# A change to a kernel

A Trainium2 kernel in Tile. Each change is traced through the code before it is run; then its result is given, and at the end why.

## The inputs

From the reference program:

~~~python
D_MODEL = 1024
BATCH = 1
SEQ = 512
DEPTH = 1
GRID_W = 64
CTX_LEN = 256
D_MIX = D_MODEL
RMS_EPS = 1e-6
A_WIDTH = D_MIX // 4
A_HEADS = 4
A_HD = A_WIDTH // A_HEADS
A_CONV = 4
LRU_C = 8.0
A_COLS = 2 * A_WIDTH
B_WIDTH = D_MIX // 4
B_HD = 64
B_HEADS = B_WIDTH // B_HD
DECAY_RANK = 64
ICLR_RANK = 64
GATE_RANK = 64
GN_EPS = 64e-5
B_COLS = 3 * B_WIDTH + DECAY_RANK + ICLR_RANK + GATE_RANK
B_SPLITS = (B_WIDTH, 2 * B_WIDTH, 3 * B_WIDTH, 3 * B_WIDTH + DECAY_RANK,
            3 * B_WIDTH + DECAY_RANK + ICLR_RANK)
C_WIDTH = D_MIX // 2
C_HD = 64
C_HEADS = C_WIDTH // C_HD
WIN_H = 8
WIN_W = 16
C_COLS = 3 * C_WIDTH
IN_COLS = A_COLS + B_COLS + C_COLS
N_EXPERTS = 32
TOP_K = 4
D_FF = D_MODEL
SWIGLU_ALPHA = 1.702
SWIGLU_LIMIT = 7.0
MOE_BLOCK = 128
kernel_name = 'hybrid_lru_rwkv7_natten_moe_dit'
~~~

The reference program's inputs, by name, type and shape:

~~~text
x: float32 [1, 512, 1024]
c: float32 [1, 1024]
ctx: float32 [1, 256, 1024]
c_ctx: float32 [1024]
ada_w: float32 [1, 1024, 6144]
ada_b: float32 [1, 6144]
norm_mix_g: float32 [1, 1024]
norm_ffn_g: float32 [1, 1024]
w_in: float32 [1, 1024, 3008]
w_out: float32 [1, 1024, 1024]
lru_conv_w: float32 [1, 2, 4, 256]
lru_conv_b: float32 [1, 2, 256]
lru_wr: float32 [1, 2, 4, 64, 64]
lru_br: float32 [1, 2, 256]
lru_wi: float32 [1, 2, 4, 64, 64]
lru_bi: float32 [1, 2, 256]
lru_lambda: float32 [1, 2, 256]
rwkv_mu: float32 [1, 2, 960]
rwkv_w0: float32 [1, 2, 256]
rwkv_w2: float32 [1, 2, 64, 256]
rwkv_a0: float32 [1, 2, 256]
rwkv_a2: float32 [1, 2, 64, 256]
rwkv_g2: float32 [1, 64, 256]
rwkv_kk: float32 [1, 256]
rwkv_ka: float32 [1, 256]
rwkv_rk: float32 [1, 4, 64]
rwkv_lnx_g: float32 [1, 256]
rwkv_lnx_b: float32 [1, 256]
na_rpb: float32 [1, 8, 15, 31]
router_w: float32 [1, 1024, 32]
router_b: float32 [1, 32]
moe_w_gu: float32 [1, 32, 1024, 2048]
moe_b_gu: float32 [1, 32, 2048]
moe_w_dn: float32 [1, 32, 1024, 1024]
moe_b_dn: float32 [1, 32, 1024]
final_g: float32 [1024]
~~~

## The kernel

This version passes the check below. Parts that the changes do not touch are left out, as marked.

~~~python
import contextlib
from contextlib import ExitStack
import numpy as np
import concourse.bass as bass
import concourse.tile as tile
from concourse import mybir
from concourse._compat import with_exitstack
from concourse.masks import make_identity
F32 = mybir.dt.float32
F32R = mybir.dt.float32r
BF16 = mybir.dt.bfloat16
I32 = mybir.dt.int32
# ... lines 13 to 16 left out
PSUM = bass.MemoryType.PSUM
DRAM = bass.MemoryType.DRAM
IOA = bass.IndirectOffsetOnAxis
D = 1024
N_TOK = 512
NCX = 256
NL = 512
T = NCX + NL
SEG = ((0, NCX), (NCX, T))
A0, B0, C0 = 0, 512, 1472
CEXP = float(np.exp(-0.5))
PRA = [('c', 8), ('cctx', 8), ('gmix', 8), ('ab', 16)]
PRB = [('convw', 16), ('convb', 4), ('br', 4), ('bi', 4), ('lam', 4), ('mu', 16),
       ('w0', 4), ('a0', 4), ('kk', 2), ('ka', 2), ('rk', 2), ('lnxg', 2), ('lnxb', 2)]
PO = {}
for _l in (PRA, PRB):
    _o = 0
    for _n, _c in _l:
        PO[_n] = _o
        _o += _c
    assert _o <= 128
def drive(gens):
    live = [[g, n, 0.0] for g, n in gens]
    while live:
        for item in list(live):
            item[2] += item[1]
            while item[2] >= 1:
                item[2] -= 1
                try:
                    next(item[0])
                except StopIteration:
                    live.remove(item)
                    break
def chain(a, b, n):
    yield from a
    for _ in range(n):
        next(b, None)
        yield
def idle(n):
# ... lines 56 to 62 stand in the diff
    def pool(self, c, **k):
        return c.enter_context(self.tc.tile_pool(**k))
    def loads(self, ctx, right):
        nc, I, ident = self.nc, self.I, self.ident
        V, S_, P_, G_ = nc.vector, nc.scalar, nc.tensor, nc.gpsimd
        self.mp = mp = self.pool(right, name="mp", bufs=1, side="right")
        self.p0 = p0 = ctx.enter_context(ExitStack())
        self.ps0 = ps0 = self.pool(p0, name="ps0", bufs=2, space=PSUM)
        xs = self.pool(p0, name="xs", bufs=1)
        row = lambda ap: ap.rearrange("(k p) -> k p", p=128)
        flat = lambda ap: ap.rearrange("d (t p) -> (d t) p", p=128)
        pra = xs.tile([128, 128], F32, name="pra")
        prb = xs.tile([128, 128], F32, name="prb")
        V.memset(pra, 0.0)
        V.memset(prb, 0.0)
        def prow(q, t, name, src):
            o = PO[name]
            q.dma_start(t[o:o + src.shape[0], :src.shape[1]], src)
        prow(nc.sync, pra, 'c', row(I['c'][0]))
        prow(nc.sync, pra, 'cctx', row(I['c_ctx']))
        prow(S_, pra, 'gmix', row(I['norm_mix_g'][0]))
        prow(S_, pra, 'ab', row(I['ada_b'][0][0:2048]))
        self.epsc = epsc = mp.tile([128, 2], F32, name="epsc")
        V.memset(epsc[:, 0:1], 1e-6)
        V.memset(epsc[:, 1:2], 64e-5)
        self.x_sb = x_sb = xs.tile([128, 6, D], F32, name="x_sb")
        for i, src in ((0, I['ctx'][0]), (2, I['x'][0][0:256]), (4, I['x'][0][256:512])):
            nc.sync.dma_start(x_sb[:, i:i + 2, :], src.rearrange("(i p) d -> p i d", p=128))
        self.xT = xs.tile([128, 8, T], F32, name="xT")
        self.ht = self.pool(p0, name="ht", bufs=2)
        self.ph = ctx.enter_context(ExitStack())
        self.hp = self.pool(self.ph, name="hp", bufs=1, side="right")
        self.wr = self.pool(self.ph, name="wr", bufs=2, side="right")
        self.psI = self.pool(self.ph, name="psI", bufs=4, space=PSUM, side="right")
# ... lines 97 to 109 left out
        self.dp = self.pool(ctx, name="mdram", bufs=1, space=DRAM)
    def late_loads(self):
        nc, I, prb = self.nc, self.I, self.prb
        G_ = nc.gpsimd
# ... lines 114 to 128 left out
        self.w2a2 = w2a2 = self.mq.tile([128, 2, 256], F32, name="w2a2")
# ... lines 130 to 132 left out
        self.g2 = self.mq.tile([64, 256], F32, name="g2")
        G_.dma_start(self.g2, I['rwkv_g2'][0])
    def constants(self):
        nc, ident, mp, xs = self.nc, self.ident, self.mp, self.xs
        V, G_ = nc.vector, nc.gpsimd
        onesf = xs.tile([128, 128], F32, name="onesf")
        V.memset(onesf, 1.0)
        self.hsel = hsel = self.mq.tile([128, 2], F32, name="hsel")
# ... lines 141 to 143 left out
        self.i2 = i2 = self.mq.tile([128, 64], F32, name="i2")
        V.tensor_copy(i2[0:64, :], ident[0:64, 0:64])
        V.tensor_copy(i2[64:128, :], ident[64:128, 64:128])
        self.onesbd = onesbd = self.mq.tile([128, 128], F32, name="onesbd")
# ... lines 148 to 165 left out
        def own(src, name):
            t = self.mq.tile([128, 64], F32, name=name)
# ... lines 168 to 173 left out
        self.m3 = m3 = self.mq.tile([128, 3, 64], F32, name="m3")
# ... lines 175 to 179 left out
        self.smask = smask = self.mq.tile([128, 256], F32, name="smask")
        G_.memset(smask, 1.0)
        G_.memset(smask.rearrange("p (c t) -> p c t", t=64)[:, :, 0:1], 0.0)
    def first_norm(self, ctx):
        nc, ident, mp, p0, x_sb, epsc = self.nc, self.ident, self.mp, self.p0, self.x_sb, self.epsc
        V, S_, P_, G_ = nc.vector, nc.scalar, nc.tensor, nc.gpsimd
        mm = P_.matmul
        bank = lambda nm: self.ps0.tile([128, 512], F32, tag="b", name=nm)
        pa = mp.tile([128, 40], F32, name="pa")
# ... lines 189 to 191 left out
        V.tensor_copy(pa, b[:, :40])
# ... lines 193 to 195 left out
        S_.activation(sg, pa[:, 0:16], AF.Sigmoid)
        V.tensor_tensor(cond[:, :, 0:2], pa[:, 0:16].rearrange("p (v k) -> p k v", v=2), sg.rearrange("p (v k) -> p k v", v=2), op=ALU.mult)
# ... lines 198 to 206 left out
        parts = ((0, NCX, (0, 1), 1), (NCX, T, (2, 3, 4, 5), 0))
# ... lines 208 to 217 left out
        self.hh = hh = self.hp.tile([128, 8, T], F32R, name="hh")
        self.hl = hl = self.hp.tile([128, 8, T], F32R, name="hl")
        self.ws0 = []
        for hf in range(2):
# ... lines 222 to 232 left out
            V.tensor_tensor(mc.rearrange("p (c h s) v -> p c h s v", c=2, h=2)[:, :, hf], b[:, :256].rearrange("p (s c v) -> p c s v", s=4, c=2)[:, :, :, 0:2],
                            pa[:, 24:40].rearrange("p (c h s) -> p c h s", c=2, h=2)[:, :, hf].unsqueeze(3).to_broadcast([128, 2, 4, 2]), op=ALU.add)
            sl = slice(8 + hf * 4, 12 + hf * 4)
            V.scalar_tensor_tensor(mc[:, sl, :], mc[:, sl, :], 1.0, pa[:, 16 + hf * 4:20 + hf * 4].unsqueeze(2).to_broadcast([128, 4, 2]), op0=ALU.add, op1=ALU.mult)
            for k in range(hf * 4, hf * 4 + 4):
                for a, e, tiles, v in parts:
                    S_.activation(hh[:, k, a:e], xT[:, k, a:e], AF.Identity, scale=mc[:, 8 + k, v:v + 1], bias=mc[:, k, v:v + 1])
                    V.tensor_scalar(xT[:, k, a:e], xT[:, k, a:e], mc[:, 8 + k, v:v + 1], mc[:, k, v:v + 1], op0=ALU.mult, op1=ALU.add)
                V.tensor_tensor(hl[:, k, :], xT[:, k, :], hh[:, k, :], op=ALU.subtract)
                if k < 2:
                    self.ws0.append(self.w_split(self.w_first, k))
        b = bank("b")
        P_.transpose(b[:, :128], self.prb, ident)
        V.tensor_copy(pb, b[:, :128])
        self.hb = hb = mp.tile([128, 16], F32, name="hb")
        self.hbo = {}
        for i, n_ in enumerate(('br', 'bi', 'w0', 'a0')):
            self.hbo[n_] = i * 4
            V.tensor_scalar(hb[:, i * 4:i * 4 + 4], pb[:, PO[n_]:PO[n_] + 4], 0.5, None, op0=ALU.mult)
        self.bias_table(self.xs)
        p0.close()
    def col(self, name, j=0):
        return self.pb[:, PO[name] + j:PO[name] + j + 1]
    def hcol(self, name, j):
        return self.hb[:, self.hbo[name] + j:self.hbo[name] + j + 1]
    def open_projection(self):
        self.sg = self.pool(self.ph, name="sg", bufs=2, side="right")
    def w_load(self, cols):
        nc = self.nc
        w_in = self.I['w_in'][0]
# ... lines 263 to 269 stand in the diff
        nc, wr = self.nc, self.wr
        h = wr.tile([128, 8, 128], F32R, tag="whi", name="whi")
        l = wr.tile([128, 8, 128], F32R, tag="wlo", name="wlo")
        sl = slice(q * 128, (q + 1) * 128)
        if scale is None:
            nc.scalar.copy(h, t[:, :, sl])
            nc.vector.tensor_tensor(l, t[:, :, sl], h, op=ALU.subtract)
        else:
            nc.scalar.activation(h, t[:, :, sl], AF.Copy, scale=scale)
            nc.vector.scalar_tensor_tensor(l, t[:, :, sl], scale, h, op0=ALU.mult, op1=ALU.subtract)
        return h, l
    def banks(self, ctxt):
        bl = self.psI.tile([128, 512], F32, tag="b", name="pl")
        return self.psI.tile([128, 512], F32, tag="b", name="pc") if ctxt else None, bl
    def project(self, w, banks, ks=range(8)):
        mm = self.nc.tensor.matmul
        h, l = w
        bc, bl = banks
        for k in ks:
            for wi, (wt, xs_) in enumerate(((h, (self.hh, self.hl)), (l, (self.hh,)))):
                for xi, xx in enumerate(xs_):
                    first = (k == 0 and wi == 0 and xi == 0)
                    last = (k == 7 and wi == 1)
                    mm(bl, wt[:, k, :], xx[:, k, NCX:T], start=first, stop=last)
                    if bc is not None:
                        mm(bc[:, :NCX], wt[:, k, :], xx[:, k, 0:NCX], start=first, stop=last)
    def projections(self, tasks):
        flat = []
# ... lines 298 to 323 left out
    def lru(self, pL, psL, xa, ga, yA):
        nc, mp = self.nc, self.mp
        V, S_, P_, G_ = nc.vector, nc.scalar, nc.tensor, nc.gpsimd
# ... lines 327 to 331 left out
        S_.activation(e_, e_, AF.Exp, scale=-1.0)
# ... lines 333 to 346 left out
        for ct in range(2):
            qs = pL.tile([128, 2, T], F32, tag="qs", name="qs")
            aa, hx = [], []
            for d in range(2):
                dc = d * 2 + ct
                xc = pL.tile([128, T], F32, tag="xc", name="xc")
# ... lines 353 to 362 left out
                for g_, pn in ((0, 'br'), (1, 'bi')):
                    t = pL.tile([128, T], F32, tag=f"g{g_}{d if g_ == 0 else ''}", name="gt")
# ... lines 365 to 369 left out
                th = pL.tile([128, T], F32, tag="th", name="th")
# ... lines 371 to 373 left out
                sq = pL.tile([128, T], F32, tag="sq", name="sq")
                S_.activation(sq, gt[0], AF.Square)
                V.scalar_tensor_tensor(qs[:, d, :], sq, 1.0, th, op0=ALU.add, op1=ALU.mult)
                h = pL.tile([128, T], F32, tag=f"hx{d}", name="hx")
# ... lines 378 to 383 left out
            for d in range(2):
# ... lines 385 to 389 left out
                else:
                    V.tensor_tensor_scan(out=hsc[:, 0:NCX][:, ::-1], data0=y[:, 0:NCX][:, ::-1], data1=u[:, 0:NCX][:, ::-1], initial=0.0, op0=ALU.mult, op1=ALU.add)
                    V.tensor_tensor_scan(out=hsc[:, NCX:T][:, ::-1], data0=y[:, NCX:T][:, ::-1], data1=u[:, NCX:T][:, ::-1], initial=hsc[:, 0:1], op0=ALU.mult, op1=ALU.add)
# ... lines 393 to 395 left out
            z = pL.tile([128, T], F32, tag="xc", name="z")[:, :NL]
# ... lines 397 to 401 left out
            V.tensor_tensor(hs[0][:, NCX:T], hs[0][:, NCX:T], hs[1][:, NCX:T], op=ALU.add)
            V.scalar_tensor_tensor(yA[:, ct, :], z, 0.5, hs[0][:, NCX:T], op0=ALU.mult, op1=ALU.mult)
            yield
    def keys(self, tp, psE):
        nc, mp = self.nc, self.mp
        V, S_, P_, G_ = nc.vector, nc.scalar, nc.tensor, nc.gpsimd
# ... lines 408 to 410 left out
        for ct in range(2):
            kk = self.kn[:, ct, :]
            V.tensor_scalar(kk, self.kx[:, ct, :], self.col('kk', ct), None, op0=ALU.mult)
            sq = tp.tile([128, T], F32, tag="st", name="sq")
            S_.activation(sq, kk, AF.Square)
            b = psE.tile([128, 512], F32, tag="b", name="n2")
            for i in range(6):
                mm(b[:, i * 2:i * 2 + 2], sq[:, i * 128:(i + 1) * 128], self.hsel, start=True, stop=True)
# ... lines 419 to 422 left out
            nb = tp.tile([128, T], F32, tag="st", name="nb")
# ... lines 424 to 436 left out
    def early(self, g, ep, psE, res):
        nc = self.nc
        V, S_, P_, G_ = nc.vector, nc.scalar, nc.tensor, nc.gpsimd
# ... lines 440 to 445 left out
        def one(d):
            XA = ep.tile([128, 2, 2, 128], F32, tag="XA", name="XA", bufs=4)
            BK = ep.tile([128, 2, 3, 128], F32, tag="BK", name="BK", bufs=4)
            PC = ep.tile([128, 2, 2], F32, tag="PC", name="PC", bufs=4)
            ba = ep.tile([128, 4, 64], F32, tag="ba", name="ba", bufs=4)
            if not lat:
                lo, hi = (g * 128, g * 128 + 128) if d == 0 else (NCX - g * 128 - 128, NCX - g * 128)
            else:
                q = (g - 2) * 128
                lo, hi = (NCX + q, NCX + q + 128) if d == 0 else (T - q - 128, T - q)
# ... lines 456 to 463 left out
            for b, dst, pn in zip(bs, (sgm, ag), ('w0', 'a0')):
                for ct in range(2):
                    bv = b[:, ct * 128:(ct + 1) * 128]
                    bv = bv[:, ::-1] if d else bv
                    S_.activation(dst[:, ct, :], bv, AF.Tanh, scale=0.5, bias=self.hcol(pn, d * 2 + ct))
            yield
            V.tensor_scalar(sgm, sgm, 1.0, None, op0=ALU.add)
            Sc = ep.tile([128, 2, 128], F32, tag="Sc", name="Sc")
            V.tensor_tensor_scan(out=Sc.rearrange("p e t -> p (e t)"), data0=self.smask, data1=sgm.rearrange("p e t -> p (e t)"), initial=0.0, op0=ALU.mult, op1=ALU.add)
            Pt = ep.tile([128, 2, 2, 65], F32, tag="Pt", name="Pt", bufs=2)
            G_.memset(Pt[:, :, :, 0:1], 1.0)
            S_.activation(Pt[:, :, :, 1:65], c64(Sc), AF.Exp, scale=-0.5 * CEXP)
            iP = ep.tile([128, 2, 128], F32, tag="iP", name="iP", bufs=2)
            S_.activation(iP, Sc, AF.Exp, scale=0.5 * CEXP)
            yield
            G_.tensor_copy(PC, Pt[:, :, :, 64])
            V.tensor_tensor(c64(XA[:, :, 0, :]), c64(tv(self.kn)), Pt[:, :, :, 0:64], op=ALU.mult)
            V.scalar_tensor_tensor(sgm, ag, 1.0, tv(self.kn), op0=ALU.add, op1=ALU.mult)
            V.scalar_tensor_tensor(BK[:, :, 0, :], sgm, -0.5, iP, op0=ALU.mult, op1=ALU.mult)
            yield
            bs = [psE.tile([128, 512], F32, tag="b", name="ba") for _ in range(2)]
            for ct in range(2):
                for c in range(2):
                    cs = slice(c * 64, (c + 1) * 64)
                    for h, b in enumerate(bs):
                        r = slice(h * 64, (h + 1) * 64)
                        mm(b[cs, ct * 64:(ct + 1) * 64], BK[r, ct, 0, cs], XA[r, ct, 0, cs], start=True, stop=True)
            for h, b in enumerate(bs):
# ... lines 492 to 498 stand in the diff
                V.tensor_scalar(ag[:, ct, :], ag[:, ct, :], self.kah[:, ct:ct + 1], self.ka1[:, ct:ct + 1], op0=ALU.mult, op1=ALU.add)
            V.tensor_tensor(ag, ag, tv(self.kx), op=ALU.mult)
            V.tensor_tensor(BK[:, :, 1, :], ag, iP, op=ALU.mult)
            if lat:
                kv = rev(self.KS[:, :, lo - NCX:hi - NCX])
                if g < 4:
                    S_.copy(kv, ag)
                else:
                    V.tensor_tensor(kv, kv, ag, op=ALU.add)
                V.tensor_tensor(c64(XA[:, :, 1, :]), c64(tv(self.rx, NCX)), Pt[:, :, :, 1:65], op=ALU.mult)
            res[(g, d)] = dict(XA=XA, BK=BK, PC=PC, ba=ba)
            yield
        a, b_ = one(0), one(1)
        next(a)
        yield
        for _ in range(3):
            next(a)
            next(b_)
            yield
        next(b_)
        nc.sync.dma_start(P, bass.AP(tensor=bad.tensor, offset=bad.offset, ap=[[16 * 65, 64], [64, 16], [1, 16]]))
        next(a)
        yield
        next(b_)
        yield
        for _ in range(WAITP):
            yield
# ... lines 526 to 538 left out
        for d in range(2):
            nc.sync.dma_start(md[d].rearrange("w b f -> b w f"), M[d * 32:(d + 1) * 32].rearrange("b w t j -> b w (t j)"))
            CX = ep.tile([128, 2, 4, 16], F32, tag="CX", name="CX", bufs=4)
            src = bass.AP(tensor=md.tensor, offset=md[d].offset, ap=[[16, 128], [2048, 8], [1, 16]])
# ... lines 543 to 545 left out
    def late(self, g, d, lp, psR, u, st):
        nc, ident = self.nc, self.ident
        V, S_, P_, G_ = nc.vector, nc.scalar, nc.tensor, nc.gpsimd
        mm = P_.matmul
        lat = g >= 2
        XA, BK, PC, ba, CX = u['XA'], u['BK'], u['PC'], u['ba'], u['CX']
# ... lines 552 to 561 left out
        def mask(j, msk):
            G_.tensor_tensor(AM[:, j], ba, msk.unsqueeze(1).to_broadcast([128, 4, 64]), op=ALU.mult)
        def blocks(w, dst):
            G_.tensor_tensor(dst.rearrange("p u (q t) -> p u q t", t=16), CX[:, w].unsqueeze(2).to_broadcast([128, 4, 4, 16]),
# ... lines 566 to 572 left out
        for ct in range(2):
# ... lines 574 to 585 left out
        for ct in range(2):
# ... lines 587 to 624 left out
        for hu, ct, h in units:
# ... lines 626 to 635 left out
        for ct in range(2):
# ... lines 637 to 683 left out
    def finish(self, fp, psR, yB):
        nc, ident = self.nc, self.ident
        V, S_, P_, G_ = nc.vector, nc.scalar, nc.tensor, nc.gpsimd
# ... lines 687 to 693 left out
        for ct in range(2):
# ... lines 695 to 709 left out
        S_.activation(var, var, AF.Sqrt, scale=1.0 / 64, bias=self.epsc[:, 1:2])
# ... lines 711 to 713 left out
        for ct in range(2):
# ... lines 715 to 719 left out
            V.tensor_tensor(q, b, self.vx[:, ct, NCX:T], op=ALU.mult)
# ... lines 721 to 740 left out
        nc.gpsimd.dma_start(rq, self.I['na_rpb'][0].rearrange("h a b -> h (a b)"))
        nc.gpsimd.tensor_copy(rr, rq[:, ::-1])
        nc.gpsimd.dma_start(rpd[16:16 + 3720].rearrange("(h a) -> h a", h=8), rr)
    def masks(self, p):
        nc = self.nc
        V, G_ = nc.vector, nc.gpsimd
        cl = p.tile([128, 1], F32, name="cl")
        cli = p.tile([128, 1], I32, name="cli")
        G_.iota(cl, [[0, 1]], base=0, channel_multiplier=1, allow_small_or_imprecise_dtypes=True)
        V.tensor_copy(cli, cl)
        V.tensor_scalar(cli, cli, 15, None, op0=ALU.bitwise_and)
        V.tensor_copy(cl, cli)
        kc = p.tile([128, 32], F32, name="kc")
        G_.iota(kc, [[1, 32]], base=0, channel_multiplier=0, allow_small_or_imprecise_dtypes=True)
        st = p.tile([128, 1], F32, name="wst")
        dd = p.tile([128, 32], F32, name="wdd")
        self.MK = MK = p.tile([128, 3, 32], F32, name="MK")
        for kind in range(3):
            if kind == 0:
                V.tensor_scalar(st, cl, -8.0, 0.0, op0=ALU.add, op1=ALU.max)
            elif kind == 1:
                V.tensor_copy(st, cl)
            else:
                V.tensor_scalar(st, cl, 8.0, 16.0, op0=ALU.add, op1=ALU.min)
            ge = MK[:, kind, :]
            V.tensor_scalar(dd, kc, st[:, 0:1], None, op0=ALU.subtract)
            V.tensor_scalar(ge, dd, 0.0, None, op0=ALU.is_ge)
# ... lines 768 to 774 stand in the diff
        rpd = self.rpd
# ... lines 776 to 793 stand in the diff
            BM = W['BM', h] = p.tile([128, 3, 256], F32, tag="BM", name="BM")
            for kd_, rel in enumerate((0, -8, -16)):
                o = 264 - (rel + 16)
                sv = bass.AP(tensor=RB.tensor, offset=RB[:, h % 2, o:o + 1].offset, ap=[RB.ap[0], [-8, 4], [-31, 8], [-1, 8]])
                G_.tensor_tensor(BM[:, kd_, :].rearrange("p (a r c) -> p a r c", a=4, r=8), sv,
                                 self.MK[:, kd_, :].rearrange("p (a c) -> p a c", a=4).unsqueeze(2).to_broadcast([128, 4, 8, 8]), op=ALU.add)
        def scores(i):
            h, j = i // 4, i % 4
            hr = slice((h % 2) * 64, (h % 2) * 64 + 64)
            b = psA.tile([128, 512], F32, tag="s", name="s")
            qv = QT[:, h % 2, j * 128:(j + 1) * 128]
            for o, a in ((0, NCX + koff[j]), (256, 0)):
                mm(b[:, o:o + 256], qv, KT[:, h % 2, a:a + 256], start=True, stop=False)
                mm(b[:, o:o + 256], qv[hr], KT[hr, 2, a:a + 256], start=False, stop=True)
            mx = p.tile([128, 8], F32, tag="mx", name="mx")
            pe = p.tile([128, 512], F32, tag="pe", name="pe")
            sw = pe[:, 0:256]
            V.tensor_tensor(sw, b[:, 0:256], W['BM', h][:, kind[j], :], op=ALU.add)
            V.tensor_reduce(mx[:, 0:1], sw, axis=AX.X, op=ALU.max)
            V.tensor_reduce(mx[:, 1:2], b[:, 256:512], axis=AX.X, op=ALU.max)
            V.tensor_scalar(mx[:, 2:3], mx[:, 0:1], mx[:, 1:2], -1.0, op0=ALU.max, op1=ALU.mult)
            S_.activation(sw, sw, AF.Exp, bias=mx[:, 2:3], accum_out=mx[:, 3:4])
            S_.activation(pe[:, 256:512], b[:, 256:512], AF.Exp, bias=mx[:, 2:3], accum_out=mx[:, 4:5])
            W[('pe', i)] = pe, mx
        def norm(i):
            pe, mx = W[('pe', i)]
            V.tensor_tensor(mx[:, 5:6], mx[:, 3:4], mx[:, 4:5], op=ALU.add)
            V.reciprocal(mx[:, 5:6], mx[:, 5:6])
            V.tensor_scalar(pe, pe, mx[:, 5:6], None, op0=ALU.mult)
        def turn(i):
            pe, mx = W.pop(('pe', i))
            b = psA.tile([128, 512], F32, tag="t", name="t")
            for t in range(4):
                P_.transpose(b[:, t * 128:(t + 1) * 128], pe[:, t * 128:(t + 1) * 128], ident)
            pT = p.tile([128, 512], F32, tag="pT", name="pT")
            S_.copy(pT, b)
            W[('pT', i)] = pT
        def values(i):
            h, j = i // 4, i % 4
            ct = h // 2
            pT = W.pop(('pT', i))
            if h % 2 == 0 and j == 0:
                W['o'] = psA.tile([128, 512], F32, tag="o", name="o")
            hs = slice((h % 2) * 64, (h % 2) * 64 + 64)
            vt = vtiles[j] + (0, 1)
            for t in range(4):
                mm(W['o'][hs, j * 128:(j + 1) * 128], VT[:, h % 2, vt[t]], pT[:, t * 128:(t + 1) * 128], start=(t == 0), stop=(t == 3))
            if h % 2 == 1 and j == 3:
                S_.copy(yC[:, ct, :].rearrange("p (r g c) -> p g r c", g=4, c=16), W['o'].rearrange("p (g r c) -> p g r c", g=4, c=16))
        with self.tc.high_priority(offset=300):
            load(0)
            table(0)
        yield
        load_v(0)
        yield
        load(1)
        load_v(1)
        yield
# ... lines 852 to 866 stand in the diff
            if i < 32:
                norm(i)
            if i <= 32:
                yield
    def heads(self, ctx, right, yA, yB, yC, ex):
# ... lines 872 to 877 stand in the diff
        sA = ctx.enter_context(ExitStack())
        q1 = self.pool(sA, name="q1", bufs=1)
        self.wa = q1.tile([128, T], F32, name="wa")
        self.gl = q1.tile([64, NL], F32, name="glo")
        self.kx, self.vx, self.kn = (q1.tile([128, 2, T], F32, name=n) for n in ("kx", "vx", "kn"))
        self.rx, self.KS = (q1.tile([128, 2, NL], F32, name=n) for n in ("rx", "KS"))
        sg = self.sg
        sE = ctx.enter_context(ExitStack())
        sL = ctx.enter_context(ExitStack())
        pL = self.pool(sL, name="pL", bufs=1)
        psL = self.pool(sL, name="psL", bufs=2, space=PSUM)
        I = self.I
        self.bd = bd = pL.tile([128, 2, 2, 2, 128], F32, name="bd")
        G_.memset(bd, 0.0)
        for g_, nm in enumerate(('lru_wr', 'lru_wi')):
            for d in range(2):
                for h in range(2):
                    G_.dma_start(bd[h * 64:(h + 1) * 64, d, g_, :, h * 64:(h + 1) * 64],
                                 I[nm][0][d].rearrange("(t h) i j -> h i t j", h=2)[h])
        xa = [pL.tile([128, T], F32, name=f"xa{q}") for q in range(2)]
        ga = [pL.tile([128, NL], F32, name=f"ga{q}") for q in range(2)]
        def use_xa(q):
            def f(bc, bl):
                S_.copy(xa[q][:, 0:NCX], bc[:, :NCX])
                S_.copy(xa[q][:, NCX:T], bl)
            return True, f
        def use_ga(q):
            return False, lambda bc, bl: S_.copy(ga[q], bl)
        mu = self.pb[:, PO['mu']:PO['mu'] + 16]
        c0t = self.mp.tile([128, 8], F32, name="c0t")
        V.tensor_tensor(c0t, mu[:, 0:8], mu[:, 8:16], op=ALU.add)
        V.tensor_scalar(c0t, c0t, -1.0, 1.0, op0=ALU.mult, op1=ALU.add)
        def shift(out, bnk, j, a, n, P=128):
            S_.activation(out[:P, a:a + n], bnk[:P, :n], AF.Copy, scale=c0t[:P, j:j + 1])
            V.scalar_tensor_tensor(out[:P, a + 1:a + n], bnk[:P, 0:n - 1], mu[:P, j:j + 1], out[:P, a + 1:a + n], op0=ALU.mult, op1=ALU.add)
            V.scalar_tensor_tensor(out[:P, a:a + n - 1], bnk[:P, 1:n], mu[:P, 8 + j:9 + j], out[:P, a:a + n - 1], op0=ALU.mult, op1=ALU.add)
        def use_b(j, t, ctxt=True, P=128):
            def f(bc, bl):
                if ctxt:
                    shift(t, bc, j, 0, NCX, P)
                    shift(t, bl, j, NCX, NL, P)
                else:
                    shift(t, bl, j, 0, NL, P)
# ... lines 921 to 929 stand in the diff
                q, blk = self.qd[ct], 64 * 512
                for w, o_, st_ in ((0, 0, 3), (1, 1, 1)):
                    nc.sync.dma_start(bass.AP(tensor=q.tensor, offset=q.offset + o_ * blk, ap=[[st_ * blk, 2], [512, 64], [1, 512]]), t[:, w, 0:NL].bitcast(F32))
            return False, f, 0.125
        def kv(bc, bl):
            t = sg.tile([128, T], F32, tag="st", name="st")
            S_.copy(t[:, 0:NCX], bc[:, :NCX])
            o, i = grid(t[:, NCX:T], bl, 8)
            S_.copy(o, i)
# ... lines 939 to 945 stand in the diff
                V.tensor_tensor(t[:, 1, 0:NCX], bc[:, :NCX], t[:, 0, 0:NCX], op=ALU.subtract)
                V.tensor_tensor(lo, i, o, op=ALU.subtract)
                nc.sync.dma_start(self.kd[ct].rearrange("w p t -> p w t"), t.bitcast(F32))
            return True, f
        def turn_v(ct, t):
            vt = sg.tile([128, 2, 9, 64], F32, tag="vt", name="vt", bufs=1)
            at = [0, 128] + [NCX + 128 * e for e in range(4)] + [NCX + 64 + 128 * e for e in range(3)]
            for i0, n in ((0, 4), (4, 4), (8, 1)):
                b = self.psI.tile([128, 512], F32, tag="b", name="vT")
                for i in range(n):
                    P_.transpose(b[:, i * 128:(i + 1) * 128], t[:, at[i0 + i]:at[i0 + i] + 128], self.ident)
                V.tensor_copy(vt[:, :, i0:i0 + n, :], b[:, :n * 128].rearrange("p (i h c) -> p h i c", i=n, h=2))
            for h in range(2):
                nc.sync.dma_start(self.vd[ct * 2 + h].rearrange("p (a c) -> p a c", a=9), vt[:, h])
        def use_v(ct):
            def f(bc, bl):
                t = kv(bc, bl)
                self.rest.append(lambda: turn_v(ct, t))
            return True, f
        tasks = [([(A0, 256)], [use_xa(0), use_xa(1)]),
                 ([(A0 + 256, 256)], [use_ga(0), use_ga(1)]),
                 ([(B0 + 256, 256)], [use_b(2, self.kx[:, 0]), use_b(3, self.kx[:, 1])]),
                 ([(B0 + 768, 192), (C0, 64)], [use_b(6, self.wa), use_b(7, self.gl, False, 64)]),
                 ([(B0 + 512, 256)], [use_b(4, self.vx[:, 0]), use_b(5, self.vx[:, 1])]),
                 ([(B0, 256)], [use_b(0, self.rx[:, 0], False), use_b(1, self.rx[:, 1], False)])]
        for p_ in range(2):
            tasks.append(([(C0 + 1024 + p_ * 256, 256)], [use_v(p_ * 2), use_v(p_ * 2 + 1)]))
# ... lines 973 to 983 left out
            for _ in range(3):
                if next(lru, 'end') == 'end':
                    done = True
                    break
            if not done:
                next(proj)
                np_ += 1
        self.np_ = np_
        sL.close()
        psE = psR = self.pool(sA, name="psE", bufs=4, space=PSUM)
        while np_ < 10:
            next(proj)
            np_ += 1
        ep = self.pool(sE, name="ep", bufs=1)
        self.sq = self.pool(self.ph, name="sq", bufs=1, side="right")
        res = {}
        def begin():
            yield from self.keys(sg, psE)
            yield from self.early(0, ep, psE, res)
        beg, ear = begin(), self.early(1, ep, psE, res)
        drive([(proj, 1), (chain(beg, ear, 4), 2)])
        self.ph.close()
        l1 = self.pool(sE, name="l1", bufs=1)
        self.YD = yB
        sts = []
        for d in range(2):
            st = dict(n=0, S=[l1.tile([128, 2, 64], F32, name=f"S{d}{i}") for i in range(2)], G=[l1.tile([128, 2, 64], F32, name=f"G{d}{i}") for i in range(2)])
# ... lines 1011 to 1026 stand in the diff
                live = [self.late(g, d, lp, psR, res.pop((g, d)), sts[d]) for d in range(2)] + [nxt]
                while live:
                    for x in list(live):
                        if next(x, 'end') == 'end':
                            live.remove(x)
                        else:
                            yield
        mod = self.modulations(aw2, psM, ex)
# ... lines 1035 to 1048 stand in the diff
        wo = {}
        def load(p, c_, hf):
            wo[c_, hf] = p.tile([128, 4, 512], F32, name=f"wo{c_}{hf}")
            nc.sync.dma_start(wo[c_, hf], wv[c_, hf])
        load(self.pool(right, name="wa", bufs=1, side="right"), 1, 0)
        psO = self.pool(right, name="psO", bufs=4, space=PSUM, side="right")
        sP.close()
        wb = self.pool(right, name="wb", bufs=1, side="right")
        load(wb, 0, 0)
        self.out = ych, wo, psO, [psO.tile([128, 512], F32, tag="o", name="o") for _ in range(4)]
        banks = self.out[3]
        def ahead():
            for k in (4, 5, 6, 7, 0, 1):
                for i in range(4):
                    P_.matmul(banks[i], ych[k][:, i * 128:(i + 1) * 128], wo[k // 4, 0][:, k % 4], start=(k == 4), stop=False)
                    yield
        drive([(self.finish(self.pool(sP, name="fp", bufs=1), psR, yB), 1), (ahead(), 4)])
        for c_ in range(2):
            load(wb, c_, 1)
        sP.close()
        sE.close()
        sA.close()
    def modulations(self, p, ps, ex):
        nc, I = self.nc, self.I
        V, G_ = nc.vector, nc.gpsimd
        mr = self.mr
        G_.memset(mr, 0.0)
        nc.gpsimd.dma_start(mr[0:128:32, 0:2, :], I['ada_b'][0][2048:6144].rearrange("(r j f) -> j r f", r=2, j=4))
# ... lines 1077 to 1093 left out
        yield from ex.biases(lambda: p.tile([128, 1024], F32, tag="aw", name="aw"))
    def output(self, right, yA, yB, yC, ex, ep):
        nc, I, ident = self.nc, self.I, self.ident
        V, S_, P_, G_ = nc.vector, nc.scalar, nc.tensor, nc.gpsimd
        mm = P_.matmul
        ych, wo, psO, banks = self.out
        op_ = self.pool(right, name="op", bufs=1, side="right")
        ps = self.pool(right, name="psT", bufs=2, space=PSUM, side="right")
        mods = [op_.tile([128, D], F32, name=f"mod{m}") for m in (2, 3, 4)] + [ex.mod5b]
# ... lines 1103 to 1105 left out
        ex.open_router(right, ep)
# ... lines 1107 to 1109 left out
        self.wl = {s: ex.load_w(s - NR) for s in SEQ_POS[:NS]}
# ... lines 1111 to 1170 left out
                ex.logits(xT, lgs[i - 1], range(4, 8))
                choose(i - 1)
                finish(i - 1)
            turn(xms[i], 0)
            lgs.append(bank())
            product(b, i, 1, range(5, 7), 0)
            ex.logits(xT, lgs[i], range(4))
            product(b, i, 1, range(7, 8), -1)
            residual(b, i, 1)
            scaled(i, 1)
            if i == 3:
                turn(xms[3], 1)
                ex.logits(xT, lgs[3], range(4, 8))
            nc.scalar.dma_start(ex.acc[i * 128:(i + 1) * 128], x[i])
            square(i, 1)
            scale(i)
        choose(3)
        finish(3)
        scr = x[0]
        ex.route(ep, lambda nm: psO.tile([128, 512], F32, tag="o", name=nm), lambda nm: ps.tile([128, 512], F32, tag="t", name=nm),
                 scr[:, :256].bitcast(BF16).rearrange("p (a b) -> p a b", a=4), scr[:, 512:].rearrange("p (a b c) -> p a b c", a=4, b=4), x[1])
NE = 32
FF = 1024
NS = 1
NR = NE - NS
NI = 64
CAPS = [192, 192, 160] + [128] * 4 + [96] * 9 + [64] * 13 + [32] * 2 + [128] * NS
# ... lines 1198 to 1204 stand in the diff
    r = PARTS.get(CAPS[s], (CAPS[s],))
    return [(n, sum(r[:i])) for i, n in enumerate(r)]
def tiles(n):
    return 1 if n > 64 else 128 // n
COLS = {}
for _T in (1, 2, 4):
    for _s in range(NE):
        for _x, (_n, _b) in enumerate(parts_of(_s)):
            if tiles(_n) == _T:
                COLS[_s, _x] = len(COLS)
NCOL = len(COLS)
OVER = 128 * NCOL
def span(T_):
    c = [COLS[s, x] for s in range(NE) for x, (n, b) in enumerate(parts_of(s)) if tiles(n) == T_]
    return min(c), max(c) + 1
class Experts:
    def __init__(self, tc, I, ident):
        self.tc, self.I, self.ident, self.nc = tc, I, ident, tc.nc
        self.w_gu, self.b_gu, self.w_dn, self.b_dn = (I[n][0] for n in ('moe_w_gu', 'moe_b_gu', 'moe_w_dn', 'moe_b_dn'))
    def constants(self, cp, zp, dp):
        nc = self.nc
        V, G_ = nc.vector, nc.gpsimd
        self.iota = cp.tile([128, NE], F32, name="iota")
        G_.iota(self.iota, [[1, NE]], base=0, channel_multiplier=0, allow_small_or_imprecise_dtypes=True)
        pf = cp.tile([128, 1], F32, name="pf")
        G_.iota(pf, [[0, 1]], base=0, channel_multiplier=1, allow_small_or_imprecise_dtypes=True)
        self.tok = cp.tile([128, 4], F32, name="tokid")
        G_.iota(self.tok, [[128, 4]], base=0, channel_multiplier=1, allow_small_or_imprecise_dtypes=True)
        self.pe = cp.tile([128, 1], F32, name="pe")
        iota1 = zp.tile([128, 128], F32, name="iota1")
        G_.iota(iota1, [[1, 128]], base=1, channel_multiplier=0, allow_small_or_imprecise_dtypes=True)
        self.pat = cp.tile([128, 128], BF16, name="iota128")
        V.tensor_copy(self.pat, iota1)
        self.second = n = CAPS[SEQ_POS[1]]
# ... lines 1239 to 1249 left out
        G_.affine_select(self.ub, self.onesb, pattern=[[1, 128]], compare_op=ALU.is_gt, fill=0.0, base=0, channel_multiplier=-1)
# ... lines 1251 to 1294 left out
    def open_ring(self, c):
        self.pools, self.turn = [(c.enter_context(self.tc.tile_pool(name="m_w", bufs=WA)), WA)], 0
        self.gp = c.enter_context(self.tc.tile_pool(name="m_g", bufs=1))
    def widen_ring(self, c):
        self.pools.append((c.enter_context(self.tc.tile_pool(name="m_w2", bufs=WB - WA)), WB - WA))
# ... lines 1300 to 1302 left out
    def load_w(self, e, after=None, last=False):
        nc = self.nc
        fixed = isinstance(e, int)
        wg = self.w_gu[e] if fixed else self.w_gu[bass.ds(e, 1)].rearrange("o d f -> (o d) f")
        wd = self.w_dn[e] if fixed else self.w_dn[bass.ds(e, 1)].rearrange("o d f -> (o d) f")
# ... lines 1308 to 1329 left out
        S_, G_ = nc.scalar, nc.gpsimd
# ... lines 1331 to 1353 left out
    def open_router(self, c, ep):
        nc = self.nc
        G_ = nc.gpsimd
# ... lines 1357 to 1364 left out
        tp = self.tp = c.enter_context(self.tc.tile_pool(name="m_r", bufs=1, side="right"))
# ... lines 1366 to 1392 left out
    def route(self, ep, bank, bank2, scr, od, more):
        nc, tc, tp = self.nc, self.tc, self.tp
        V, S_, P_, G_ = nc.vector, nc.scalar, nc.tensor, nc.gpsimd
# ... lines 1396 to 1414 left out
        V.scalar_tensor_tensor(key, cnt, float(NE), self.desc, op0=ALU.mult, op1=ALU.add)
# ... lines 1416 to 1443 left out
        V.tensor_scalar(one, iota[:, :NE], self.order[:, SEQ_POS[1]:SEQ_POS[1] + 1], None, op0=ALU.is_equal)
# ... lines 1445 to 1525 left out
        G_ = nc.gpsimd
# ... lines 1527 to 1563 left out
    def open_groups(self, c):
        pool = lambda **k: c.enter_context(self.tc.tile_pool(**k))
        self.sl = pool(name="m_l", bufs=1)
        self.sp = pool(name="m_s", bufs=1)
        self.pa = pool(name="m_pa", bufs=6, space=PSUM)
# ... lines 1569 to 1638 left out
    def group(self, subs, wts, pick, X):
        nc, sp, pt, ident, mod5b, b3 = self.nc, self.sp, self.pt, self.ident, self.mod5b, self.b3
        V, mm = nc.vector, nc.tensor.matmul
        bank = lambda nm: self.pa.tile([128, 512], F32, tag="b", name=nm)
# ... lines 1643 to 1762 left out
    def run(self, wl, ep):
        nc, tc = self.nc, self.tc
        s0 = SEQ_POS[0]
        X = self.turned([(128, None, None, None)], [self.rows])
        banks = lambda i, second: sum((2 if n > 64 else 1) if second else 4 // tiles(n) for n, b in parts_of(SEQ_POS[i]))
        e = None
        subs2, R = self.groups_of(SEQ_POS[1]), [self.rows2]
        ordered = ExitStack()
        ordered.enter_context(tc.manual_schedule(engines={mybir.EngineType.PE}))
# ... lines 1772 to 1775 left out
        for i, s in enumerate(SEQ_POS):
            more = i + 1 < NE
            if more:
                s2 = SEQ_POS[i + 1]
# ... lines 1780 to 1784 left out
            if more:
                X = self.turned(subs, R)
                if i + 2 < NE:
                    subs2 = self.groups_of(SEQ_POS[i + 2])
# ... lines 1789 to 1804 left out
        ordered.close()
# ... lines 1806 to 1808 left out
        with tc.If(n_over > 0), tc.tile_pool(name="m_x", bufs=1) as xp:
# ... lines 1810 to 1827 left out
            with tc.For_i(0, n_over, 1) as i:
                e = nc.sync.value_load(iti[0:1, bass.ds(i, 1)], min_val=0, max_val=NE - 1)
                wts = self.load_w(e)
                ec = xp.tile([128, 2], F32, name="xec")
                nc.sync.dma_start(ec[:, 0:1], self.xe[bass.ds(i, 1)].to_broadcast([128, 1]))
                V.tensor_tensor(ec[:, 1:2], ec[:, 0:1], self.pe, op=ALU.is_equal)
                tb = xp.tile([128, 2], F32, name="xtb")
                for h in range(2):
                    nc.sync.dma_start(tb[h * 64:(h + 1) * 64], self.tab[OVER:].rearrange("(b p) v -> b p v", p=64)[bass.ds(i, 1)].rearrange("o p v -> (o p) v"))
# ... lines 1837 to 1841 left out
_INS = ['x', 'c', 'ctx', 'c_ctx', 'ada_w', 'ada_b', 'norm_mix_g', 'norm_ffn_g', 'w_in', 'w_out',
# ... lines 1843 to 1848 left out
def tile_block(ctx: ExitStack, tc: tile.TileContext, I, out: bass.AP):
    nc = tc.nc
    V, S_, G_ = nc.vector, nc.scalar, nc.gpsimd
    pool = lambda c, **k: c.enter_context(tc.tile_pool(**k))
    cp = pool(ctx, name="cp", bufs=1)
    dp = pool(ctx, name="dp", bufs=1, space=DRAM)
# ... lines 1855 to 1858 left out
    right = ctx.enter_context(ExitStack())
    yp = pool(right, name="yp", bufs=1, side="right")
    yA = yp.tile([128, 2, NL], F32, name="yA")
    yB = yp.tile([128, 2, NL], F32, name="yB")
    yC = yp.tile([128, 4, NL], F32, name="yC")
    left = ctx.enter_context(ExitStack())
    m.mq = pool(left, name="mq", bufs=1)
    with tc.tile_pool(name="zp", bufs=1) as zp:
        m.loads(ctx, right)
# ... lines 1868 to 1870 left out
        m.first_norm(ctx)
    with ExitStack() as mx:
        m.heads(mx, right, yA, yB, yC, ex)
    left.close()
    ep = pool(ctx, name="m_one", bufs=1)
    ex.mod5b = ep.tile([128, D], F32, name="mod5b")
    with ExitStack() as mo:
        ex.open_ring(mo)
        m.output(right, yA, yB, yC, ex, ep)
        right.close()
        ex.open_groups(mo)
        ex.widen_ring(mo)
        ex.run(m.wl, ep)
    fp = pool(ctx, name="fin", bufs=1)
# ... lines 1885 to 1894 left out
        S_.activation(o, t, AF.Square, accum_out=st[:, a:a + 1])
# ... lines 1896 to 1899 left out
def kernel(**inputs):
# ... lines 1901 to 1903 left out
    from concourse import mybir as _mybir
    from concourse.bass_utils import run_bass_kernel_spmd as _run
# ... lines 1906 to 1916 left out
~~~

## The check

Each version is built for the chip and then run in the instruction-level simulator with its race detector on. The run must end, and the outputs must be finite and agree with the reference within bounds. A version can fail by a data race, a semaphore race, a deadlock, NaN or inf, wrong values, a read of memory that it has not written, or a refusal by the build. The simulator fills memory that was never written with NaN and refuses most reads of bytes that still belong to an earlier tile. Tile gives a tile its slot at its first write; tiles of one tag take their slots in the order in which the code first writes them, while other ready work may be reordered; a deadlock over slots is found when the kernel is built.

## Change 1, to the kernel above

~~~diff
--- before.py
+++ after.py
@@ -56,7 +56,7 @@
     for _ in range(n):
         yield
 WAITP = 2
-ATT0 = 8
+ATT0 = 4
 class Mixer:
     def __init__(self, tc, I, ident):
         self.tc, self.I, self.ident, self.nc = tc, I, ident, tc.nc
@@ -263,7 +263,7 @@
         t = self.wr.tile([128, 8, 256], F32, tag="wraw", name="wraw")
         o = 0
         for c0, w in cols:
-            nc.scalar.dma_start(t[:, :, o:o + w], w_in[:, c0:c0 + w].rearrange("(k p) c -> p k c", p=128))
+            nc.sync.dma_start(t[:, :, o:o + w], w_in[:, c0:c0 + w].rearrange("(k p) c -> p k c", p=128))
             o += w
         return t
     def w_split(self, t, q, scale=None):
@@ -492,7 +492,7 @@
                 S_.copy(ba.rearrange("p (e h) t -> p e h t", h=2)[:, :, h], b[:, :128].rearrange("p (e t) -> p e t", e=2))
             for c in range(2):
                 dst = bass.AP(tensor=bad.tensor, offset=bad[d * 8 + c].offset, ap=[[64, 64], [2 * 64 * 65, 4], [1, 64]])
-                S_.dma_start(dst, ba[c * 64:(c + 1) * 64])
+                nc.sync.dma_start(dst, ba[c * 64:(c + 1) * 64])
             yield
             S_.copy(BK[:, :, 2, :], tv(self.vx))
             for ct in range(2):
@@ -768,7 +768,7 @@
             V.tensor_scalar(dd, dd, 15.0, None, op0=ALU.is_le)
             V.tensor_tensor(ge, ge, dd, op=ALU.mult)
             V.tensor_scalar(ge, ge, 1e30, -1e30, op0=ALU.mult, op1=ALU.add)
-    def attention(self, p, psA, yC):
+    def attention(self, p, pq, psA, yC):
         nc, ident = self.nc, self.ident
         V, S_, P_, G_ = nc.vector, nc.scalar, nc.tensor, nc.gpsimd
         mm = P_.matmul
@@ -776,18 +776,18 @@
         kind = (0, 1, 1, 2)
         koff = (0, 64, 192, 256)
         vtiles = ((2, 3), (6, 7), (7, 8), (4, 5))
-        QT = p.tile([128, 2, 512], F32R, name="QT", bufs=1)
-        KT = p.tile([128, 3, T], F32R, name="KT", bufs=1)
-        VT = p.tile([128, 2, 9, 64], F32, name="VT", bufs=1)
-        RB = p.tile([128, 2, 266], F32, name="RB", bufs=1)
+        QT = pq.tile([128, 2, 512], F32R, name="QT", bufs=1)
+        KT = pq.tile([128, 3, T], F32R, name="KT", bufs=1)
+        VT = pq.tile([128, 2, 9, 64], F32, name="VT", bufs=1)
+        RB = pq.tile([128, 2, 266], F32, name="RB", bufs=1)
         W = {}
         def load(h):
             ct, o = h // 2, h % 2
             kd = self.kd[ct]
             nc.sync.dma_start(RB[:, o, 0:265], bass.AP(tensor=rpd.tensor, offset=rpd.offset + 16 + 201 - 7 * 31 + h * 465, ap=[[31, 8], [1, 16], [1, 265]]))
-            G_.dma_start(QT[:, o], self.qd[ct, o])
-            G_.dma_start(KT[:, o], bass.AP(tensor=kd.tensor, offset=kd.offset + o * 64 * T, ap=[[0, 2], [T, 64], [1, T]]))
-            G_.dma_start(KT[o * 64:(o + 1) * 64, 2], kd[1, o * 64:(o + 1) * 64])
+            nc.sync.dma_start(QT[:, o].bitcast(F32), self.qd[ct, o])
+            nc.sync.dma_start(KT[:, o].bitcast(F32), bass.AP(tensor=kd.tensor, offset=kd.offset + o * 64 * T, ap=[[0, 2], [T, 64], [1, T]]))
+            nc.sync.dma_start(KT[o * 64:(o + 1) * 64, 2].bitcast(F32), kd[1, o * 64:(o + 1) * 64])
         def load_v(h):
             nc.sync.dma_start(VT[:, h % 2], self.vd[h].rearrange("p (a c) -> p a c", a=9))
         def table(h):
@@ -852,15 +852,15 @@
         for i in range(34):
             if i >= 2:
                 values(i - 2)
-                if i % 4 == 1 and i < 28:
+                if i % 4 == 2 and 4 < i < 28:
                     load_v(i // 4 + 1)
                 yield
             if i < 32:
                 scores(i)
                 if i % 4 == 1 and i < 28:
                     table(i // 4 + 1)
-                if i % 4 == 3 and i < 24:
-                    load(i // 4 + 2)
+                if i % 4 == 0 and 0 < i < 28:
+                    load(i // 4 + 1)
                 yield
             if 1 <= i <= 32:
                 turn(i - 1)
@@ -872,6 +872,7 @@
         nc, tc = self.nc, self.tc
         V, S_, P_, G_ = nc.vector, nc.scalar, nc.tensor, nc.gpsimd
         self.open_projection()
+        self.masks(self.mq)
         self.qd = self.dp.tile([4, 2, 128, 512], F32, name="qd")
         self.kd = self.dp.tile([4, 2, 128, T], F32, name="kd")
         self.vd = self.dp.tile([8, 128, 9 * 64], F32, name="vd")
@@ -921,9 +922,13 @@
             return ctxt, f
         def grid(out, bl, c):
             return out.rearrange("p (g r c) -> p r g c", g=64 // c, c=c), bl.rearrange("p (r g c) -> p r g c", g=64 // c, c=c)
+        def qk_home(ct):
+            if ct % 2:
+                return yC.rearrange("p a b -> p (a b)")[:, :2 * T].rearrange("p (w t) -> p w t", w=2).bitcast(F32R)
+            return self.sq.tile([128, 2, T], F32R, tag="qk", name="qk")
         def use_q(ct):
             def f(bc, bl):
-                t = self.sq.tile([128, 2, T], F32R, tag="qk", name="qk")
+                t = qk_home(ct)
                 o, i = grid(t[:, 0, 0:NL], bl, 16)
                 S_.copy(o, i)
                 V.tensor_tensor(grid(t[:, 1, 0:NL], bl, 16)[0], i, o, op=ALU.subtract)
@@ -939,7 +944,7 @@
             return t
         def use_k(ct):
             def f(bc, bl):
-                t = self.sq.tile([128, 2, T], F32R, tag="qk", name="qk")
+                t = qk_home(ct)
                 (o, i), lo = grid(t[:, 0, NCX:T], bl, 8), grid(t[:, 1, NCX:T], bl, 8)[0]
                 S_.copy(t[:, 0, 0:NCX], bc[:, :NCX])
                 S_.copy(o, i)
@@ -1011,16 +1016,16 @@
             G_.memset(st['S'][0], 0.0)
             sts.append(st)
         pa = self.pool(sE, name="pa", bufs=2)
-        pa1 = self.pool(sE, name="pa1", bufs=1)
+        sQ = ctx.enter_context(ExitStack())
         sW = ctx.enter_context(ExitStack())
+        pq = self.pool(sQ, name="pq", bufs=1, side="right")
         aw2 = self.pool(sW, name="aw2", bufs=2, side="right")
         sX = ctx.enter_context(ExitStack())
         psM = self.pool(sX, name="psM", bufs=1, space=PSUM, side="right")
         psA = self.pool(sX, name="psA", bufs=1, space=PSUM, side="right")
-        self.masks(pa1)
         sP = ctx.enter_context(ExitStack())
         lp = self.pool(sP, name="lp", bufs=2)
-        att = self.attention(pa, psA, yC)
+        att = self.attention(pa, pq, psA, yC)
         def rule():
             for g in range(6):
                 nxt = iter(()) if g == 5 else self.early(g + 1, ep, psE, res) if g else ear
@@ -1035,14 +1040,15 @@
         run = rule()
         next(att)
         def attend():
-            yield from idle(2)
+            yield from idle(1)
             yield from chain(idle(0), att, 1)
-            yield from idle(2)
+            yield from idle(1)
             yield from chain(idle(0), att, 1)
             yield from idle(ATT0)
             yield from att
-        drive([(run, 2), (attend(), 1), (chain(idle(2), mod, 1000), 0.25)])
+        drive([(run, 2), (attend(), 1), (chain(idle(1), mod, 1000), 0.25)])
         sW.close()
+        sQ.close()
         sX.close()
         ych = [yA[:, 0], yA[:, 1], yB[:, 0], yB[:, 1]] + [yC[:, c_] for c_ in range(4)]
         wv = I['w_out'][0].rearrange("(c k p) (h f) -> c h p k f", k=4, p=128, h=2)
@@ -1198,7 +1204,7 @@
 PARTS = {192: (128, 64), 160: (128, 32), 96: (64, 32)}
 SIG7 = float(1.0 / (1.0 + np.exp(-1.702 * 7.0)))
 assert len(CAPS) == NE
-SEQ_POS = list(range(NR, NE)) + [29, 28, 20, 8, 27, 3, 23, 7, 15, 21, 2, 26, 25, 0, 22, 5, 19, 11, 18, 4, 12, 24, 16, 1, 9, 10, 14, 17, 13, 6, 30]
+SEQ_POS = list(range(NR, NE)) + [29, 11, 12, 3, 24, 4, 13, 17, 10, 27, 23, 0, 16, 6, 25, 7, 5, 9, 30, 28, 1, 20, 15, 14, 21, 8, 19, 2, 18, 26, 22]
 assert sorted(SEQ_POS) == list(range(NE))
 WB, WA = 8, 6
 def parts_of(s):
~~~

### Trace

1. Hunks in order.
- `ATT0` goes from 8 to 4: the start of attention inside `attend`.
- `w_load`: the DMA into `wraw` moves from `nc.scalar` to `nc.sync`.
- `early`: the DMA of `ba` to DRAM `bad` moves from `S_` to `nc.sync`.
- `attention` takes a pool `pq`; QT, KT, VT and RB come from it.
- `load`: three DMAs move from `G_` to `nc.sync`, with destinations bitcast to F32.
- `load_v` and `load` inside the 34-trip loop move to other values of `i`.
- `heads`: `self.masks(self.mq)` runs at the start; the old call with `pa1` goes, and so does `pa1`.
- `qk_home`: odd `ct` stages in `yC` instead of tag `qk`.
- `sQ`/`pq` open on the right under `aw2` and close after `sW`.
- The idles in `attend` and before `mod` shrink.
- `SEQ_POS` is permuted.

2. `w_load` and `bad`. Is either DMA illegal on the sync queue? `wraw` is F32 and is filled from `w_in` through a queue that was already HWDGE (`nc.scalar`); `ba` to `bad` left `S_`, also HWDGE. The Trainium skill's DMA page puts SP and ACT in the same class, so neither operand gains a cast. The read back, `nc.sync.dma_start(P, bass.AP(tensor=bad.tensor, ...))`, now shares the queue with its producer, and that page warns that one queue does not order a read behind a write. The order must come from a completion wait. Both DMAs touch `bad` under the Tile tracker, which derived the same RAW edge when the writer was on ACT, and the tracker inserts the wait. Closed by the dependency on `bad`, not by the queue.

3. `load` on sync. Old: `G_.dma_start(QT[:, o], self.qd[ct, o])`, F32 to F32R, which the skill calls a cast and allows only from GpSimd. New: `nc.sync.dma_start(QT[:, o].bitcast(F32), self.qd[ct, o])`, F32 to F32, a plain copy. So HWDGE is allowed. Does dropping the cast change values? `qd` and `kd` are filled from `t...bitcast(F32)`, where `t` is F32R and was written as F32R by `S_.copy(o, i)` and `V.tensor_tensor(..., op=ALU.subtract)`. The bits are already rounded, so a byte copy yields the same operand. Whether a verifier demands an F32R-typed producer for QT and KT is on no printed line; that stays as a residual risk.

4. Shapes there. KT source `[[0, 2], [T, 64], [1, T]]` is 2 x 64 x 768 into 128 x 768. The RB load on `nc.sync` already pairs 8 x 16 x 265 with 128 x 265, so the form builds on that queue. The leading dim of 2 limits the copy to two engines, which costs time only. There are 128 rows of 3072 bytes, far under 65,535 descriptors per engine.

5. The loop: slots by parity `h % 2`. Before it: `load(0)`, `table(0)`, `load_v(0)`, `load(1)`, `load_v(1)`.
- i=1: `scores(1)`, `table(1)`; RB slot 1 was filled by `load(1)`.
- i=4: `scores(4)` (head 1, j=0), then `load(4//4+1)` = `load(2)` into slot 0. Head 0's last read was `scores(3)`, so nothing of head 0 is lost. `scores(5)` to `scores(7)` read QT[:, 1], KT[:, 1] and `KT[64:128, 2]`; the load writes `KT[0:64, 2]`. Disjoint.
- i=5: `table(2)` reads RB slot 0, loaded one trip earlier in program order.
- i=8: `scores(8)` is head 2 and reads what `load(2)` wrote; then `load(3)` fills slot 1, last read by `scores(7)`.
- i=24: `load(7)`; i=25: `table(7)`; i=28: `scores(28)`, head 7. i=28 loads nothing, as 28 < 28 is false.
Heads 0 to 7 each load once.

6. `load_v`: condition `i % 4 == 2 and 4 < i < 28`, so i=6, 10, ..., 26 give heads 2 to 7. At i=6 `values(4)` (head 1) has just been written; head 0's last, `values(3)`, ran at i=5. `values(8)`, head 2, comes at i=10, before that trip's `load_v(3)`, whose slot was last read by `values(7)` at i=9. i=2 is excluded, so `load_v(1)` is not repeated. Right for every head.

7. BM has two slots: `table(2)` at i=5 replaces head 0, last used by `scores(3)`. No cycle.

8. `yC` as a staging area. Shape `[128, 4, 512]` flattens to 2048 elements; 2*T = 1536 fits. View `[128, 2, 768]`, F32R of the same width. Are unwritten bytes read? `use_q` writes columns 0:512 of both halves and its DMA reads `t[:, w, 0:NL]`: the same. `use_k` writes 0:NCX and NCX:T of both halves before `t.bitcast(F32)` goes out. Every byte read has a writer.

9. Are `yC`'s reuses ordered? Odd `ct` gives four users (q1, q3, k1, k3), each writing the same tile after the previous user's DMA read. They are accesses to one Tile tile, so WAR edges arise. The final `S_.copy(yC[:, ct, :]...)` in `values` comes after `drive([(proj, 1), ...])` drained the projections, and for `ct` 0 to 2, whose columns the staging view covers, it also carries a WAR edge on the staging DMAs. `yC` sits in `yp`, opened before `m.loads`, and stays live until `right.close()`. `ych` reads it after attention wrote all four `ct`. No stale staging survives.

10. `masks(self.mq)`. `m.mq` exists before `heads` and `left.close()` follows it, so MK outlives its reads in `table`. Can `mq` still grow with other pools open above it? `c0t = self.mp.tile(...)` does that on the right with `hp` and `wr` open, and `constants` does it in `mq` with `zp` open. Growth is about 0.7 KiB, matched later by the loss of `pa1`. Tag clashes: printed `mq` names (w2a2, g2, hsel, i2, onesbd, m3, smask) differ from cl, cli, kc, wst, wdd, MK; the names passed to `own` are left out.

11. Pools. QT, KT, VT and RB (about 20 KiB) move from left `pa` to right `pq`, opened after `self.ph.close()`; the sum over both sides is unchanged there. Right stack: `pq`, then `aw2`; closed `sW`, then `sQ`, in LIFO order. `psM` and `psA` are PSUM, closed by `sX`. All reads of QT, KT and VT are inside `drive`, before `sQ.close()`. Afterwards the left side holds less than before.

12. Idles and `ATT0`: they only move attention earlier relative to the rule. The first attention step needs `qd`, `kd`, `rpd` and MK, all emitted before `next(att)`. Tag order inside `att` does not depend on the pacing.

13. `SEQ_POS`: 31, then 29, 11, 12, 3, 24, 4, 13, 17, 10, 27, 23, 0, 16, 6, 25, 7, 5, 9, 30, 28, 1, 20, 15, 14, 21, 8, 19, 2, 18, 26, 22: 32 entries, each of 0 to 31 once, so the assert holds. `SEQ_POS[0]` and `[1]` stay 31 and 29, so `self.second` stays 32 and the `order` column is the same. The neighbour banks in the first product range over 1 to 6 as before; caps 192 (0, 1) now sit between 64-caps, the lighter neighbours. The group bodies and PE schedule in `run` are left out.

14. Weighing. No printed line yields a fault. The riskiest new access is the reuse of `yC` under F32R views, closed by `return yC.rearrange(...)[:, :2 * T]...` staying inside one tracked tile whose final writes come after the projections. What remains is the builder's view of F32R operands filled by an F32 DMA, and unseen space or slot limits in the expert run. The forecast is that the version passes.

Verdict before the run: it passes the check (chance of passing: 73 in 100).

### Result

The version passed the check. It also gave the right result on a Trainium2 chip.

## Why change 1 passed

A near version was refused by the build:

~~~text
ValueError: only gpsimd can initiate dmas that cast (dtypes that differ, or float32r to float32r), but attempted to cast in_=AP(tensor=Tile(name='qd_599', shape=VecI64([4, 2, 128, 512]), dtype=dt.float32, base_partition=0, manual_sbuf_range=None, manual_base_name=None, donated_from=None), offset=0, ap=[[512, 128], [1, 512]], const_val=None, runtime_checks=(), dep_tracking_offset=None) to out=AP(tensor=Tile(name='QT_2389', shape=VecI64([128, 2, 512]), dtype=dt.float32r, base_partition=0, manual_sbuf_range=None, manual_base_name=None, donated_from=None), offset=0, ap=[[1024, 128], [1, 512]], const_val=None, runtime_checks=(), dep_tracking_offset=None)
[cut]
~~~

From that version to this one:

~~~diff
--- before.py
+++ after.py
@@ -786,7 +786,7 @@
             kd = self.kd[ct]
             nc.sync.dma_start(RB[:, o, 0:265], bass.AP(tensor=rpd.tensor, offset=rpd.offset + 16 + 201 - 7 * 31 + h * 465, ap=[[31, 8], [1, 16], [1, 265]]))
-            nc.sync.dma_start(QT[:, o], self.qd[ct, o])
-            nc.sync.dma_start(KT[:, o], bass.AP(tensor=kd.tensor, offset=kd.offset + o * 64 * T, ap=[[0, 2], [T, 64], [1, T]]))
-            nc.sync.dma_start(KT[o * 64:(o + 1) * 64, 2], kd[1, o * 64:(o + 1) * 64])
+            nc.sync.dma_start(QT[:, o].bitcast(F32), self.qd[ct, o])
+            nc.sync.dma_start(KT[:, o].bitcast(F32), bass.AP(tensor=kd.tensor, offset=kd.offset + o * 64 * T, ap=[[0, 2], [T, 64], [1, T]]))
+            nc.sync.dma_start(KT[o * 64:(o + 1) * 64, 2].bitcast(F32), kd[1, o * 64:(o + 1) * 64])
         def load_v(h):
             nc.sync.dma_start(VT[:, h % 2], self.vd[h].rearrange("p (a c) -> p a c", a=9))
~~~

The place most easily broken is `load`, where three loads leave `G_` for `nc.sync`. `QT` and `KT` are F32R tiles, while `self.qd` and `kd` are F32 DRAM tiles. The near version issued `nc.sync.dma_start(QT[:, o], self.qd[ct, o])`, and the build refused it: "only gpsimd can initiate dmas that cast (dtypes that differ, or float32r to float32r)", naming `qd` as float32 and `QT` as float32r. The message states the deciding rule, and the Trainium skill's DMA page agrees: a cast during DMA is SWDGE only, and a float32r destination always casts.

The passing version writes `QT[:, o].bitcast(F32)`, and likewise for both `KT` loads, so both ends are float32 and the sync queue may issue a plain copy.

Losing the cast should not alter values: the staged tiles from `qk_home` are F32R, written by `S_.copy(o, i)` and `V.tensor_tensor(..., op=ALU.subtract)`, and stored through `.bitcast(F32)`. The bits in `qd` and `kd` thus already come from F32R writes, and the run and the chip gave right results.

The second risk, staging odd `ct` in `yC`, holds because the view stays within one tile: 2 x 768 = 1536 of 2048 columns.

The trace in hindsight. Step 3 decided it: the old loads were casts allowed only from GpSimd, and the bitcast makes both ends F32. The result settles its doubt about an F32R-typed producer and the space doubt in step 14.

The counts of step 13 hold. `CAPS` holds 192, 192 and 160, then four of 128, nine of 96 at 7 to 15, and 64 at 16 to 28. Expert 0 stands between 23 (64) and 16 (64), and expert 1 between 28 (64) and 20 (64). In the first product 192 splits into 128 and 64, giving 4 + 2 = 6 banks, and 32 gives 1, so the range is 1 to 6. Step 12 says too much with "they only move attention earlier": the shorter idle before `mod` also starts the modulations earlier, which did no harm.

To carry over. When a DMA moves from GpSimd to a sync or scalar queue, compare the dtypes of both ends: a float32r end makes it a cast, which only GpSimd may issue. If both are viewed as float32, check that the stored bits were already written as float32r.
